# A change to a kernel

A Trainium2 kernel in raw Bass. Each change is traced through the code before it is run; then its result is given, and at the end why.

## The inputs

From the reference program:

~~~python
D_MODEL = 1024
BATCH = 1
SEQ = 256
DEPTH = 2
HEAD_DIM = 64
MIX_WIDTH = D_MODEL
DIFF_WIDTH = MIX_WIDTH // 2
MOBA_WIDTH = MIX_WIDTH - DIFF_WIDTH
DIFF_HEADS = DIFF_WIDTH // (2 * HEAD_DIM)
DIFF_V_DIM = 2 * HEAD_DIM
MOBA_HEADS = MOBA_WIDTH // HEAD_DIM
PROJ_WIDTH = 3 * DIFF_WIDTH + 3 * MOBA_WIDTH
N_BIAS_HEADS = DIFF_HEADS + MOBA_HEADS
D_FF = ((8 * D_MODEL // 3 + 127) // 128) * 128
CONV_WIDTH = 3
DIFF_Q_BLOCK = 128
MOBA_BLOCK = 256
MOBA_TOPK = 3
MOBA_Q_CHUNK = 64
REL_BUCKETS = 32
REL_MAX_EXACT = REL_BUCKETS // 2
REL_MAX_DISTANCE = 1024
NORM_EPS = 1e-6
GRID_W = 64
CTX_LEN = 256
MIX_WIDTH_2 = D_MODEL
A_HEADS = MIX_WIDTH_2 // (2 * HEAD_DIM)
A_WIDTH = A_HEADS * HEAD_DIM
DECAY_LORA = 64
ICLR_LORA = 64
GATE_LORA = 128
B_HEADS = MIX_WIDTH_2 // (2 * HEAD_DIM)
B_KV_HEADS = 2
WINDOW = 128
BLOCK = 128
C_HEADS = MIX_WIDTH_2 // (2 * HEAD_DIM)
NA_KH = 8
NA_KW = 16
NA_QC = 16
NA_KC = 32
D_HEADS = MIX_WIDTH_2 // (2 * HEAD_DIM)
D_KV_HEADS = 2
def setup_inputs(seed=0):
    out = dict(first_inputs(seed))
    for name, value in second_inputs(seed + 1).items():
        if name != "x":
            out[name + "_2"] = value
    return out
def setup_inputs(seed=0):
    import zlib
    import numpy as np
    out = dict(_drawn_inputs(seed))
    spreads = {}
    factors = {'ln_attn_g': 3.881,
     'qk_norm_g': 5.699,
     'diff_subln_g': 6.801,
     'ln_ffn_g': 4.736,
     'conv_b': 4.69,
     'g_post_mix_2': 13.652,
     'g_pre_ff_2': 11.17,
     'g_post_ff_2': 16.459,
     'a_w2_2': 22.273,
     'a_a0_2': 6.065,
     'a_gn_w_2': 24.531,
     'a_gn_b_2': 56.944,
     'b_sink_2': 45.798,
     'c_rpb_2': 10.391,
     'd_q_gain_2': 8.0,
     'd_k_gain_2': 8.0,
     'a_k_k_2': 2.757,
     'a_r_k_2': 4.145}
    for name, (base, spread) in spreads.items():
        noise = np.random.default_rng([zlib.crc32(name.encode()), seed]).standard_normal(out[name].shape)
        drawn = base * np.exp(spread * noise) if base else spread * noise
        out[name] = __import__('jax').numpy.asarray(drawn.astype(out[name].dtype))
    for name, factor in factors.items():
        out[name] = (out[name] * factor).astype(out[name].dtype)
    return out
~~~

## The kernel

This version passes the check below. Parts that the changes do not touch are left out, as marked.

~~~python
import math
from contextlib import ExitStack
import numpy as np
import concourse.bass as bass
from concourse import mybir
F32 = mybir.dt.float32
U8 = mybir.dt.uint8
ALU = mybir.AluOpType
ACT = mybir.ActivationFunctionType
AX_X = mybir.AxisListType.X
P = 128
D = 1024
KT = D // P
SEQ = 256
TT = SEQ // P
DEPTH = 2
HD = 64
REL_BUCKETS = 32
N_BIAS = 12
D_FF = 2816
FT = D_FF // P
# ... lines 22 to 27 stand in the diff
GN_EPS = 64e-5
NEG = -1e30
SCALE = HD ** -0.5
LAMBDA_INIT = [0.8 - 0.6 * math.exp(-0.3 * i) for i in range(DEPTH)]
CH = 64
NCH = 2 * SEQ // CH
DECAY = math.exp(-0.5)
RING = 5
SLOT = 4 * 512
GRID_W, NA_KH, NA_KW = 64, 8, 16
# ... lines 38 to 82 left out
def packed(parts):
    at, where = 0, {}
# ... lines 85 to 88 left out
KEEP, KEEP_AT = packed(constants()[0])
FIRST, FIRST_AT = packed(constants()[1])
MASKS, MASKS_AT = packed(constants()[2])
# ... lines 92 to 102 left out
def first_and_second_block(nc, I, consts, out):
    with ExitStack() as ctx:
        def sb(name, shape, dt=F32):
            return ctx.enter_context(nc.sbuf_tensor(name, shape, dt))
        made = {}
        def sem(name):
            if name not in made:
                made[name] = ctx.enter_context(nc.semaphore(name))
            return made[name]
        ring = sb("ring", [P, RING, SLOT])
# ... lines 113 to 116 left out
        masks = sb("masks", [P, MASKS.shape[1]], U8)
        mod = sb("mod", [P, DEPTH, 6 * KT, 2])
        mod_gain = sb("mod_gain", [P, DEPTH, 2, KT, 2])
        mod_gate = sb("mod_gate", [P, DEPTH, 2, KT, 2])
# ... lines 121 to 130 stand in the diff
        t5_scratch = nc.dram_tensor("t5_scratch", [N_BIAS, 384], F32, kind="Internal").ap()
        def const(name):
            at, n = KEEP_AT[name]
            return keep[:, at:at + n]
        def mask(name):
            at, n = MASKS_AT[name]
            return masks[:, at:at + n]
        ident, head_ones, flip64, ones = const("ident"), const("head_ones"), const("flip64"), const("ones")
        stat_at = [0]
# ... lines 140 to 146 stand in the diff
                self.at = at
            def take(self, *shape):
                n = int(np.prod(shape))
                v = arena[:, self.at:self.at + n]
                self.at += n
                assert self.at <= n_arena, self.at
                if len(shape) == 2:
                    v = v.rearrange("p (a b) -> p a b", a=shape[0])
                elif len(shape) == 3:
                    v = v.rearrange("p (a b c) -> p a b c", a=shape[0], b=shape[1])
                elif len(shape) == 4:
                    v = v.rearrange("p (a b c d) -> p a b c d", a=shape[0], b=shape[1], c=shape[2])
                return v
# ... lines 160 to 166 left out
        def col(name, i=0, n=1):
            if name == "conv_w":
                return pcol[:, 4 + i // P, i % P:i % P + n]
            g, r = param_at[name]
            return pcol[:, g, r + i:r + i + n]
        acc_at, tr_at, sc_at = {}, {}, {}
        fills = [0, 0, 0]
        def stage(key, acc=0, tr=0, sc=0):
            acc_at[key], tr_at[key], sc_at[key] = fills
            fills[0] += acc
            fills[1] += tr
            fills[2] += sc
        acc_full, tr_full, sc_full = sem("acc_full"), sem("tr_full"), sem("sc_full")
# ... lines 180 to 182 left out
        POOLS = {"acc": (banks, acc_full, acc_drained), "tr": (trs, tr_full, tr_drained), "sc": (scs, sc_full, sc_drained)}
        def bank(pool, f):
            return POOLS[pool][0][f % len(POOLS[pool][0])]
        def claim(pe, pool, f):
            b, _, drained = POOLS[pool]
            if f >= len(b):
                pe.wait_ge(drained[f % len(b)], f // len(b))
            return b[f % len(b)]
        def filled(eng, pool, f):
            b, full, _ = POOLS[pool]
            eng.wait_ge(full, f + 1)
            return b[f % len(b)]
        def drain(pool, f):
            _, _, drained = POOLS[pool]
            return drained[f % len(drained)]
        def wait_drained(eng, pool, f):
            _, _, drained = POOLS[pool]
            eng.wait_ge(drained[f % len(drained)], f // len(drained) + 1)
        chunks = []
        release = []
        chunk_at = {}
        partial = [0]
        chunk_read = sem("chunk_read")
        def plan_tok(key, w, kts, f0, blocks):
            chunk_at[key] = len(chunks)
            n = w.shape[1]
            view = w.rearrange("(k p) n -> p k n", p=P)
            for c, tts in enumerate(blocks):
                f0 += len(tts)
                for k0 in range(0, kts, 4):
                    chunks.append(view[:, k0:min(k0 + 4, kts), 512 * c:min(512 * c + 512, n)])
                    if k0 + 4 >= kts:
                        release.append((acc_full, f0))
                    else:
                        partial[0] += 1
                        release.append((chunk_read, partial[0]))
        def plan_feat(key, w, cols, fills_of):
            chunk_at[key] = len(chunks)
            view = w.rearrange("(k p) n -> p k n", p=P)
# ... lines 222 to 243 stand in the diff
            stage(("norm", key), tr=4)
        def pairs(ncols):
            return [(c, min(c + 256, ncols)) for c in range(0, ncols, 256)]
        for l in range(DEPTH):
# ... lines 248 to 262 stand in the diff
            return [acc_at[key] + min(i + 2, n) for i in range(0, n, 2)]
        plan_norm(("mix", 0, 1))
        plan_norm(("mix", 0, 0))
        stage("projA", acc=AT)
        plan_feat("projA", I["w_in_even_2"][0][:, 0:A_IN], pairs(A_IN), pair_fills("projA", AT))
        stage("projB", acc=8, tr=8)
        plan_tok("projB", I["w_in_even_2"][0][:, A_IN:A_IN + 768], KT, acc_at["projB"], [ALL] * 2)
# ... lines 270 to 276 stand in the diff
                stage(("chunk", d, s), acc=28, tr=3)
        stage("rwkv_out", acc=8, tr=8)
        stage("post_mix0", acc=4 + 8)
# ... lines 280 to 304 left out
        r1 = Region()
        t5_bias = r1.take(N_BIAS, SEQ)
        xn = r1.take(TT, D)
        at1 = r1.at
        hT = r1.take(KT, SEQ)
# ... lines 310 to 315 left out
        y1 = r1.take(TT, D)
        yT1 = r1.take(KT, SEQ)
        r1b = Region(at1 + KT * SEQ)
# ... lines 319 to 325 stand in the diff
        lrow = r0.take(520)
        lprod = r0.take(2 * DEPTH * HD)
        lsum = r0.take(8)
# ... lines 329 to 335 stand in the diff
        norm_ss = norm_ms = norm_rs = stats(2 * 16)
        norm_summed, norm_mean, norm_rstd, norm_xn = (
            sem("norm_summed"), sem("norm_mean"), sem("norm_rstd"), sem("norm_xn"))
        dve_chain = sem("dve_chain")
# ... lines 340 to 344 left out
        def norm_act(act, key, src, ready):
            n = norm_n[key]
            ready(act)
            if n:
                act.wait_ge(tr_full, tr_at[("norm", [k for k in norm_n if norm_n[k] == n - 1][0])] + 4)
# ... lines 350 to 352 left out
        def norm_pool(pool, key):
            n = norm_n[key]
            pool.wait_ge(norm_mean, n + 1)
            pool.tensor_tensor(norm_rs[:, 2 * n:2 * n + 2], norm_ms[:, 2 * n:2 * n + 2], half[:, 0:2],
                               ALU.pow).then_inc(norm_rstd, 1)
        def norm_dve(dve, key, src, ready, gain, shift, dst):
# ... lines 359 to 367 left out
            for g in range(4):
                f = tr_at[("norm", key)] + g
                ps = filled(dve, "tr", f)
                for i in range(2):
                    kt = 2 * g + i
# ... lines 373 to 375 left out
        def norm_pe(pe, key):
            n = norm_n[key]
            for g in range(4):
                f = tr_at[("norm", key)] + g
                ps = claim(pe, "tr", f)
                for i in range(2):
                    for tt in range(TT):
                        if g == 0 and i == 0:
                            pe.wait_ge(norm_xn, 2 * n + tt + 1)
                        kt = 2 * g + i
# ... lines 386 to 422 left out
        class Attention:
# ... lines 424 to 446 left out
            def turn(self, pe, u):
                pe.wait_ge(att_comb, self.base + u + 1)
                b = self.blocks(u)
                for i in range(self.tr[u + 1] - self.tr[u]):
                    ps = claim(pe, "tr", self.tr[u] + i)
                    for n, (m, kb) in enumerate(b[4 * i:4 * i + 4]):
                        ins = pe.transpose(ps[:, n * P:(n + 1) * P], self.prob[:, u % 2, m, kb * P:(kb + 1) * P], ident)
                    ins.then_inc(tr_full, 1)
# ... lines 455 to 564 left out
        def setup_act_dma(act):
# ... lines 566 to 572 left out
            for g, group in enumerate(PARAM_GROUPS):
                r = 0
                for name, n in group:
                    src = I[name]
                    letters = "abcd"[:len(src.shape)]
                    flat = src.rearrange(" ".join(letters) + " -> (" + " ".join(letters) + ")") if len(letters) > 1 else src
                    if name in HALF_ROWS:
                        for hd in range(2):
                            act.dma_start(prow[r:r + n, g, hd * HD:(hd + 1) * HD],
                                          flat.rearrange("(n c) -> n c", c=HD)).then_inc(params_landed, 16)
# ... lines 583 to 590 left out
        def setup_pool(pool):
            pool.memset(prow[:, :, :], 0.0).then_inc(params_cleared, 1)
            pool.memset(half[:, :], -0.5).then_inc(half_set, 1)
            pool.wait_ge(half_set, 1)
        def setup_pe(pe):
            pe.wait_ge(keep_landed, 32)
            pe.wait_ge(params_landed, 16 * n_param_dmas)
            for i in range(2):
                f = tr_at["params"] + i
                ps = claim(pe, "tr", f)
# ... lines 601 to 606 stand in the diff
            pe.wait_ge(rows_landed, 48)
            pe.wait_ge(first_landed, 16)
            f = acc_at["t5"]
            pe.matmul(claim(pe, "acc", f)[0:N_BIAS, 0:384], relb[0:REL_BUCKETS, :], first_const("bucket_hot")[0:REL_BUCKETS, :],
                      start=True, stop=True).then_inc(acc_full, 1)
            pe.wait_ge(t5_landed, 16)
            for i in range(N_BIAS // 2):
                ps = claim(pe, "acc", f + 1 + i)
                pe.matmul(ps[:, :], first_const("flip"), hankel[:, 2 * i:2 * i + 2, :], start=True, stop=True).then_inc(acc_full, 1)
        def setup_dve(dve):
            dve.wait_ge(keep_landed, 32)
            dve.tensor_copy(masks[:, :], mask_rows[:, :]).then_inc(masks_set, 1)
            for i in range(2):
                f = tr_at["params"] + i
# ... lines 621 to 626 stand in the diff
            link(dve, dve.tensor_tensor(prods, lam[:, :, 0, :], lam[:, :, 1, :], ALU.mult))
            dve.tensor_reduce(lsum[0:1, 0:4], prods, AX_X, ALU.add).then_inc(lam_prod, 1)
            dve.wait_ge(lam_exp, 1)
# ... lines 630 to 634 left out
            dve.tensor_copy(bcast[:, :], ps[:, 0:10]).then_inc(bcast_set, 1)
            dve.wait_ge(bcast_set, 1)
            dve.tensor_scalar(neg_sink[:, :], bcast[:, 2:10], -1.0, None, ALU.mult).then_inc(drain("acc", acc_at["bcast"]), 1)
            f = acc_at["t5"]
            dve.tensor_copy(t5_vec[0:N_BIAS, :], filled(dve, "acc", f)[0:N_BIAS, 0:384]).then_inc(drain("acc", f), 1)
            for i in range(N_BIAS // 2):
                ps = filled(dve, "acc", f + 1 + i)
# ... lines 642 to 651 stand in the diff
            act.dma_start(t5_scratch, t5_vec[0:N_BIAS, :]).then_inc(t5_stored, 16)
            act.wait_ge(t5_stored, 16)
# ... lines 654 to 700 stand in the diff
                                         ALU.add, ALU.mult)
                dve.tensor_tensor(mod_gate[:, l, w], gate, col(post, KT * l, KT).unsqueeze(2).broadcast_to([P, KT, 2]),
                                  ALU.mult).then_inc(mod_ready, 1)
        QK = {0: 0, 1: 1, 3: 2, 4: 3}
        PREV = {1: 0, 2: 1, 4: 3, 5: 4}
        qk_squared, qk_mean, qk_rstd = sem("qk_squared"), sem("qk_mean"), sem("qk_rstd")
        qk_ss = qk_ms = qk_rs = stats(8 * 8)
        def qkv_pe(pe, l):
            norm_wait(pe, ("attn", l))
            g = chunk_at[("qkv", l)]
            for cb in range(6):
                f = acc_at[("qkv", l)] + 2 * cb
                for k0 in (0, 4):
                    w = landed(pe, g)
                    g += 1
                    for tt in range(TT):
# ... lines 717 to 720 left out
                        if k0:
                            ins.then_inc(acc_full, 1)
                    if k0 == 0:
                        ins.then_inc(chunk_read, 1)
# ... lines 725 to 737 left out
        def qkv_act(act, l):
            for cb in range(6):
# ... lines 740 to 749 left out
                if cb in PREV and QK[PREV[cb]] % 2 == 1:
                    for tt in range(TT):
                        t, ps, dst = qk_turned(act, l, 2 * QK[PREV[cb]] + tt)
# ... lines 753 to 758 left out
        def qkv_dve(dve, l):
            for cb in range(6):
# ... lines 761 to 777 left out
                if cb in PREV and QK[PREV[cb]] % 2 == 0:
                    for tt in range(TT):
                        t, ps, dst = qk_turned(dve, l, 2 * QK[PREV[cb]] + tt)
# ... lines 781 to 825 left out
        def yT1_pe(pe, l, att):
# ... lines 827 to 829 left out
            for g in range(4):
                f = tr_at[("yT1", l)] + g
                ps = claim(pe, "tr", f)
                for i in range(2):
                    for tt in range(TT):
                        kt = 2 * g + i
                        ins = pe.transpose(ps[:, i * SEQ + tt * P:i * SEQ + (tt + 1) * P], y1[:, tt, kt * P:(kt + 1) * P], ident)
                ins.then_inc(tr_full, 1)
        def yT1_dve(dve, l):
            for g in range(4):
                f = tr_at[("yT1", l)] + g
                ps = filled(dve, "tr", f)
                dst = yT1[:, 2 * g:2 * g + 2, :].rearrange("p a b -> p (a b)")
# ... lines 843 to 851 left out
        def add_dve(dve, f0):
            for hf in range(2):
                for tt in range(TT):
# ... lines 855 to 857 left out
                    dve.tensor_tensor(x, x, ps[:, :], ALU.add).then_inc(drain("acc", f), 1)
        conv_scaled, conv_done, act_done, g_done = sem("conv_scaled"), sem("conv_done"), sem("act_done"), sem("g_done")
# ... lines 860 to 874 stand in the diff
            for i in range(FT + 1):
                n = FT * l + i
                if i < FT:
# ... lines 878 to 880 left out
                    for s in range(2):
                        act.activation(conv[:, i % 2, s, :], ps[:, s * SEQ:(s + 1) * SEQ], ACT.Identity,
                                       bias=col("conv_b", l * 2 * FT + s * FT + i), scale=conv_col(l, 2, i, s)).then_inc(conv_scaled, 1)
                if i >= 1:
                    wait_drained(act, "acc", acc_at[("up1", l)] + i - 1)
                    act.activation(act_g[:, (i - 1) % 2, :], conv[:, (i - 1) % 2, 0, :], ACT.Silu).then_inc(act_done, 1)
        def up1_dve(dve, l):
            for i in range(FT):
                f = acc_at[("up1", l)] + i
                dve.wait_ge(conv_scaled, 2 * (FT * l + i) + 2)
                ps = bank("acc", f)
                for j, back in ((1, 1), (0, 2)):
                    for s in range(2):
                        c = conv[:, i % 2, s, back:SEQ]
                        ins = dve.scalar_tensor_tensor(c, ps[:, s * SEQ:(s + 1) * SEQ - back], conv_col(l, j, i, s), c, ALU.mult, ALU.add)
# ... lines 896 to 901 stand in the diff
                pool.tensor_tensor(gT[:, i, :], act_g[:, i % 2, :], conv[:, i % 2, 1, :], ALU.mult).then_inc(g_done, 1)
        def down1_pe(pe, l):
            pe.wait_ge(g_done, FT * (l + 1))
# ... lines 905 to 922 left out
        r3 = Region(0)
        kk = r3.take(4, S2)
        kd_sum = r3.take(4, S2)
# ... lines 926 to 929 left out
        r3 = Region(at_rwkv)
        lc = r3.take(4, S2)
        kka = r3.take(4, S2)
# ... lines 933 to 940 left out
        nq = r3.take(4, 4, P)
        xi = r3.take(4, P)
        xiT = r3.take(4, P)
        yi = r3.take(4, P)
# ... lines 945 to 951 stand in the diff
        y_st = yT[:, 0:4, :].rearrange("p j (c v) -> p j c v", c=NCH)
        def tail(at):
            r = Region(at)
            return r.take(4, D), r.take(2, D), r.take(2, KT, P), r.at
        o_mix0, gate_mix0, diag_mix0, _ = tail(at2)
# ... lines 957 to 962 left out
        ctx_landed, lora_landed, g2_landed = sem("ctx_landed"), sem("lora_landed"), sem("g2_landed")
        near_landed = sem("near_landed")
# ... lines 965 to 969 left out
        shift_mid_set, shift_scaled, lora_in = sem("shift_mid_set"), sem("shift_scaled"), sem("lora_in")
# ... lines 971 to 1024 left out
        def dup_heads(ps, n=2):
# ... lines 1026 to 1066 left out
        def yTB_pe(pe):
            for key in ("attBl", "attBc"):
                for u in (6, 7):
                    wait_drained(pe, "sc", sc_at[key] + u)
            for tt in ALL:
# ... lines 1072 to 1075 left out
                ins.then_inc(tr_full, 1)
        def yTB_act(act):
            for tt in ALL:
# ... lines 1079 to 1122 stand in the diff
                pe.wait_ge(lora_in, 1)
            s = slice(d * 64, d * 64 + 64)
            for j in range(4):
                for i, x in enumerate((pA[s, 12, :], pA[s, 13, :])):
                    ps = claim(pe, "acc", acc_at[("prep", d)] + 2 * j + i)
                    pe.matmul(ps[:, :], lora[s, i, j * P:(j + 1) * P], x, start=True, stop=True).then_inc(acc_full, 1)
        def prep_act(act, d):
            if d:
                act.wait_ge(acc_full, acc_at[("chunk", 0, NCH - 1)] + 28)
            for j in range(4):
                if j >= 2:
                    act.wait_ge(prep_done, 4 * d + j - 1)
                for i, (x, b) in enumerate(((sig, "a_w0_2"), (iclr, "a_a0_2"))):
                    f = acc_at[("prep", d)] + 2 * j + i
                    act.activation(x[:, j % 2, :], filled(act, "acc", f)[:, :], ACT.Sigmoid, bias=col(b, 4 * d + j)).then_inc(drain("acc", f), 1)
            if d:
                act.dma_start(g2, I["a_g2_2"][0]).then_inc(g2_landed, 16)
            act.wait_ge(cum_done, d + 1)
            act.activation(f_step[:, :], l_step[:, :], ACT.Exp, scale=-DECAY).then_inc(decay_ready, 1)
        def prep_dve(dve, d):
            edge = const("scan_edge")
# ... lines 1144 to 1150 stand in the diff
                x = lc[:, j, :]
                if d == 0:
                    dve.tensor_tensor_scan(x, edge[:, 0:S2], sig[:, j % 2, :], 0.0, ALU.mult, ALU.add)
# ... lines 1154 to 1173 left out
        pe_exp, ar_done, bk_done, bd_done = sem("pe_exp"), sem("ar_done"), sem("bk_done"), sem("bd_done")
        xi_set = sem("xi_set")
# ... lines 1176 to 1310 left out
        def chunk_dve(dve, d, s):
# ... lines 1312 to 1328 left out
            wide = lambda lev, i: mask(f"{names[i]}{lev}").unsqueeze(1).broadcast_to([P, 2, P])
# ... lines 1330 to 1333 left out
            for lev in range(6):
                for g in range(2):
# ... lines 1336 to 1338 left out
                    if lev == 0:
                        dve.copy_predicated(xi[:, jj, :], wide(0, 0), two(ps, 0))
                        wait_drained(dve, "acc", F["nq"] + g)
# ... lines 1342 to 1362 left out
            else:
                ins = dve.tensor_tensor(y, y, ps, ALU.add)
            ins.then_inc(drain("acc", F["y"]), 1)
# ... lines 1366 to 1379 stand in the diff
            squares = lc[:, :, :].rearrange("p j (c v) -> p (j c) v", v=CH)
            for j in range(4):
                dve.scalar_tensor_tensor(kd_sum[:, j, :], rr[:, j, :], col("a_r_k_2", j), kd_sum[:, j, :], ALU.mult, ALU.mult).then_inc(bonus_in, 1)
# ... lines 1383 to 1387 left out
            dve.tensor_scalar(gn_var[:, :], gn_sq[:, :], 1.0 / HD, GN_EPS, ALU.mult, ALU.add).then_inc(gn_var_ready, 1)
            dve.wait_ge(gn_rstd, 1)
            dve.tensor_tensor(y_all, y_all, wide(gn_rs[:, :]), ALU.mult).then_inc(y_normed, 1)
            for j in range(4):
# ... lines 1392 to 1395 left out
                dve.tensor_tensor(lc[:, j, :], filled(dve, "acc", f)[:, :], vf[:, j, :], ALU.mult).then_inc(drain("acc", f), 1)
# ... lines 1397 to 1399 left out
                dve.tensor_tensor(a, a, filled(dve, "acc", f + 1)[:, :], ALU.mult).then_inc(drain("acc", f + 1), 1)
# ... lines 1401 to 1416 left out
        def rwkv_out_act(act):
            for j in range(4):
                for i in range(2):
                    f = tr_at["rwkv_out"] + 2 * j + i
                    ps = filled(act, "tr", f)[0:CH, :].rearrange("p (c x) -> p c x", c=4)
                    for hd in range(2):
                        h = slice(hd * HD, hd * HD + HD)
                        dst = yT[h, j, i * SEQ:(i + 1) * SEQ].rearrange("p (c t) -> p c t", c=4)
# ... lines 1425 to 1473 left out
                        dve.tensor_copy(self.o[:, t, hf * 512:(hf + 1) * 512], bank("acc", f)[:, :]).then_inc(drain("acc", f), 1)
# ... lines 1475 to 1527 left out
        o_mix1, gate_mix1, diag_mix1, _ = tail(at2)
        def near_dma(act):
# ... lines 1530 to 1534 left out
            for qt in range(2):
                for i in range(2):
                    r = 2 * qt + i
                    for h in range(8):
                        src = bass.AP(tensor=rpb.tensor, offset=(h * nd + NA_KH - 1 - r) * nc_ + NA_KW - 1 - (GRID_W - 1),
# ... lines 1540 to 1630 left out
        def yT2_pe(pe):
# ... lines 1632 to 1634 left out
            for g in range(4):
                f = tr_at["yT1_2"] + g
                ps = claim(pe, "tr", f)
                for i in range(2):
                    for tt in range(TT):
                        kt = 2 * g + i
# ... lines 1641 to 1659 left out
        def mod_norms(l, w):
            out = []
            for s in ((1, 0) if (l, w) != (1, 1) else (0,)):
# ... lines 1663 to 1666 left out
                at = SEQ if s == 0 and (l, w) != (1, 1) else 0
# ... lines 1668 to 1670 left out
        out_stored = sem("out_stored")
# ... lines 1672 to 1680 left out
        def mix_lhs(y):
            return lambda kt, tt: y[:, kt, tt * P:(tt + 1) * P]
        block = ctx.enter_context(nc.Block())
        @block.sync
# ... lines 1685 to 1694 stand in the diff
        @block.gpsimd
        def _(pool):
            setup_pool(pool)
# ... lines 1698 to 1722 left out
            for key, *_ in mod_norms(1, 1):
                norm_pool(pool, key)
            ff1.pool_rstd(pool)
# ... lines 1726 to 1737 stand in the diff
            for key, src, ready, *_ in mod_norms(0, 0):
                norm_act(act, key, src, ready)
            projA_act(act)
# ... lines 1741 to 1744 left out
            act.dma_start(lora[:, 0, :], I["a_w2_2"][0].rearrange("d l c -> (d l) c")).then_inc(lora_landed, 16)
            act.dma_start(lora[:, 1, :], I["a_a2_2"][0].rearrange("d l c -> (d l) c")).then_inc(lora_landed, 16)
# ... lines 1747 to 1768 left out
            ff1.scalar(act)
        @block.tensor
# ... lines 1771 to 1780 stand in the diff
                norm_pe(pe, ("ffn", l))
                up1_pe(pe, l)
# ... lines 1783 to 1800 left out
            for tt in (2, 3):
                wait_drained(pe, "tr", tr_at["yTB"] + tt)
# ... lines 1803 to 1829 left out
            tok_gemm(pe, "ff2_1", ff1.f0, FT2, [LAT] * 2, mix_lhs(hid))
        @block.vector
# ... lines 1832 to 1841 stand in the diff
                norm_dve(dve, ("ffn", l), h_lat, stream_ready(l, "ffn"), lambda kt: col("ln_ffn_g", KT * l + kt), None, hT)
                up1_dve(dve, l)
                add_dve(dve, acc_at[("down1", l)])
            dve.wait_ge(mod_ready, 2 * DEPTH)
# ... lines 1846 to 1878 left out
def kernel(**inputs):
# ... lines 1880 to 1888 left out
    for name, a in (("const_keep", KEEP), ("const_first", FIRST), ("const_masks", MASKS)):
        arrays[name] = a
        consts.append(nc.dram_tensor(name, a.shape, mybir.dt.from_np(a.dtype), kind="ExternalInput").ap())
# ... lines 1892 to 1895 left out
~~~

## The check

Each version is built for the chip and then run in the instruction-level simulator with its race detector on. The run must end, and the outputs must be finite and agree with the reference within bounds. A version can fail by a data race, a semaphore race, a deadlock, NaN or inf, wrong values, a read of memory that it has not written, or a refusal by the build. The simulator fills memory that was never written with NaN and refuses most reads of bytes that still belong to an earlier tile. The race detector takes semaphore waits and drains, with what follows from them, as order. Queue order serves between TensorE's matmuls and transposes, except in the row-tile case below; on another engine it does not order a compute instruction's write after an earlier compute instruction's read, whatever the distance. It also counts as data races, when nothing orders them, two engines on one PSUM bank and 32-partition quadrant, reads included; two matmuls from different row tiles of one tiling mode into one bank and quadrant; and two Pool instructions in which different Q7 cores both read or both write the same 16 partitions, the cores being counted from each operand's start partition. A wait on an engine's compute instruction covers its earlier compute instructions. Most reads of SBUF or PSUM bytes last written under another tensor's name are refused, padding included.

## Change 1, to the kernel above

~~~diff
--- before.py
+++ after.py
@@ -22,6 +22,7 @@
 D_FF2 = 4096
 FT2 = D_FF2 // P
 CONV = 3
+N_ADA = 6 * D // 256
 A_IN = 1920
 AT = A_IN // P
 EPS = 1e-6
@@ -121,10 +122,10 @@
         silu_c = sb("silu_c", [P, KT, 2])
         bcast = sb("bcast", [P, 10])
         neg_sink = sb("neg_sink", [P, 8])
-        stat = sb("stat", [P, 1250])
-        n_arena = 32520
+        stat = sb("stat", [P, 1320])
+        n_arena = 32418
         arena = sb("arena", [P, n_arena])
-        half = sb("half", [P, 8])
+        half = sb("half", [P, 4 * NCH])
         banks = [ctx.enter_context(nc.psum_tensor(f"acc{i}", [P, 512], F32)) for i in range(4)]
         trs = [ctx.enter_context(nc.psum_tensor(f"tr{i}", [P, 512], F32)) for i in range(2)]
         scs = [ctx.enter_context(nc.psum_tensor(f"sc{i}", [P, 512], F32)) for i in range(2)]
@@ -140,7 +141,7 @@
         def stats(n):
             at = stat_at[0]
             stat_at[0] += n
-            assert stat_at[0] <= 1250
+            assert stat_at[0] <= 1320
             return stat[:, at:at + n]
         class Region:
             def __init__(self, at=0):
@@ -222,22 +223,41 @@
             for (c0, c1), f in zip(cols, fills_of):
                 chunks.append(view[:, :, c0:c1])
                 release.append((acc_full, f))
+        up_chunk, ada_chunk = {}, {}
+        def ada_after(i):
+            spare = N_ADA - FT
+            return [i] if i < FT - spare else [FT - spare + 2 * (i - FT + spare) + b for b in range(2)]
+        def plan_up(l):
+            up = I["w_up"][l].rearrange("(k p) (s n) -> p k s n", p=P, s=2)
+            ada = I["w_ada_2"][l].rearrange("(k p) n -> p k n", p=P)
+            for i in range(FT):
+                up_chunk[l, i] = len(chunks)
+                chunks.append(up[:, :, :, i * P:(i + 1) * P])
+                release.append((acc_full, acc_at[("up1", l)] + i + 1))
+                for c in ada_after(i):
+                    ada_chunk[l, c] = len(chunks)
+                    chunks.append(ada[:, :, 256 * c:256 * c + 256])
+                    release.append((sc_full, sc_at[("up1", l)] + c + 1))
+        def is_up(g):
+            return len(chunks[g].shape) == 4
         def slot(g):
+            if is_up(g):
+                return ring[:, g % RING, :].rearrange("p (k s n) -> p k s n", k=KT, s=2)
             k, n = chunks[g].shape[1], chunks[g].shape[2]
             return ring[:, g % RING, 0:k * n].rearrange("p (k n) -> p k n", k=k)
         weights_landed = [sem(f"weights_landed{i}") for i in range(RING)]
         def landed(pe, g):
-            pe.wait_ge(weights_landed[g % RING], 16 * (g // RING + 1))
+            dmas = sum(2 if is_up(c) else 1 for c in range(g % RING, g + 1, RING))
+            pe.wait_ge(weights_landed[g % RING], 16 * dmas)
             return slot(g)
+        def load(sp, g):
+            dst, src = slot(g), chunks[g]
+            for d, s in [(dst[:, :, s, :], src[:, :, s, :]) for s in range(2)] if is_up(g) else [(dst, src)]:
+                sp.dma_start(d, s).then_inc(weights_landed[g % RING], 16)
         LAT = [0, 1]
         ALL = [0, 1, 2, 3]
         LATS = [2, 3]
         stage("params", tr=2)
-        stage("bcast", acc=1)
-        stage("t5", acc=1 + N_BIAS // 2)
-        for l in range(DEPTH):
-            stage(("ada", l), acc=12, tr=12)
-            plan_tok(("ada", l), I["w_ada_2"][l], KT, acc_at[("ada", l)], [[0]] * 12)
         norm_n = {}
         def plan_norm(key):
             norm_n[key] = len(norm_n)
@@ -248,15 +268,16 @@
             plan_norm(("attn", l))
             stage(("qkv", l), acc=12, tr=8)
             plan_tok(("qkv", l), I["w_in"][l], KT, acc_at[("qkv", l)], [LAT] * 6)
+            if l == 0:
+                stage("bcast", acc=1)
+                stage("t5", acc=1 + N_BIAS // 2)
             stage(("att1", l), acc=32, tr=16, sc=16)
             stage(("yT1", l), tr=4)
             stage(("out1", l), acc=4)
             plan_tok(("out1", l), I["w_out"][l], KT, acc_at[("out1", l)], [LAT] * 2)
             plan_norm(("ffn", l))
-            stage(("up1", l), acc=FT)
-            plan_feat(("up1", l), I["w_up"][l],
-                      [(o + 256 * c, o + 256 * c + 256) for c in range(FT // 2) for o in (0, D_FF)],
-                      [acc_at[("up1", l)] + 2 * c + 2 for c in range(FT // 2) for _ in range(2)])
+            stage(("up1", l), acc=FT, sc=N_ADA)
+            plan_up(l)
             stage(("down1", l), acc=4)
             plan_tok(("down1", l), I["w_down"][l], FT, acc_at[("down1", l)], [LAT] * 2)
         def pair_fills(key, n):
@@ -270,7 +291,7 @@
         stage("attBl", acc=16, tr=16, sc=8)
         stage("attBc", acc=16, tr=8, sc=8)
         stage("yTB", tr=4)
-        stage("kk", acc=4)
+        stage("kk", acc=1, tr=4)
         for d in range(2):
             stage(("prep", d), acc=8)
             for s in range(NCH):
@@ -319,7 +340,7 @@
         gT = r1b.take(FT, SEQ)
         conv = r1b.take(2, 2, SEQ)
         act_g = r1b.take(2, SEQ)
-        r0 = Region(at1)
+        r0 = Region(max(r1.at, r1b.at))
         prow = r0.take(len(PARAM_GROUPS), P)
         first = r0.take(FIRST.shape[1])
         mask_rows = r0.take(MASKS.shape[1])
@@ -329,7 +350,6 @@
         relb = r0.take(N_BIAS)
         t5_vec = r0.take(384)
         hankel = r0.take(N_BIAS, SEQ)
-        mod_row = r0.take(2, 512)
         def first_const(name):
             at, n = FIRST_AT[name]
             return first[:, at:at + n]
@@ -601,6 +621,7 @@
                 for n, g in enumerate(range(4 * i, min(4 * i + 4, len(PARAM_GROUPS)))):
                     ins = pe.transpose(ps[:, n * P:(n + 1) * P], prow[:, g, :], ident)
                 ins.then_inc(tr_full, 1)
+        def setup_bias_pe(pe):
             pe.wait_ge(bcast_row, 2)
             f = acc_at["bcast"]
             pe.matmul(claim(pe, "acc", f)[:, 0:10], ones[0:1, :], lprod[0:1, 0:10], start=True, stop=True).then_inc(acc_full, 1)
@@ -621,6 +642,7 @@
                 ps = filled(dve, "tr", f)
                 n = min(4, len(PARAM_GROUPS) - 4 * i)
                 dve.tensor_copy(pcol[:, 4 * i:4 * i + n, :], ps[:, 0:n * P].rearrange("p (a b) -> p a b", a=n)).then_inc(drain("tr", f), 1)
+        def setup_bias_dve(dve):
             dve.wait_ge(rows_landed, 48)
             lam = lrow[0:1, 0:512].rearrange("p (a two c) -> p a two c", a=4, two=2)
             prods = lprod[0:1, 0:256].rearrange("p (a c) -> p a c", a=4)
@@ -642,10 +664,9 @@
                 dve.tensor_tensor(t5_bias[:, 2 * i:2 * i + 2, :], ps[:, :].rearrange("p (a b) -> p a b", a=2),
                                   first_const("causal").unsqueeze(1).broadcast_to([P, 2, SEQ]), ALU.add)\
                    .then_inc(drain("acc", f + 1 + i), 1)
-        def setup_act(act):
+        def setup_bias_act(act):
             act.wait_ge(lam_prod, 1)
             act.activation(lsum[0:1, 4:8], lsum[0:1, 0:4], ACT.Exp).then_inc(lam_exp, 1)
-            wait_drained(act, "tr", tr_at["params"])
             act.activation(silu_c[:, :, 0], col("c_2", 0, KT), ACT.Silu)
             act.activation(silu_c[:, :, 1], col("c_ctx_2", 0, KT), ACT.Silu).then_inc(silu_ready, 1)
             wait_drained(act, "acc", acc_at["t5"])
@@ -654,47 +675,27 @@
             act.dma_start(hankel[:, :, :], bass.AP(tensor=t5_scratch.tensor, offset=0, ap=[[1, P], [384, N_BIAS], [1, SEQ]]))\
                .then_inc(t5_landed, 16)
         mod_ready = sem("mod_ready")
-        def ada_pe(pe, l):
-            if l == 0:
+        def ada_pe(pe, l, i):
+            if l == 0 and i == 0:
                 pe.wait_ge(silu_ready, 1)
-            def turn(c):
-                wait_drained(pe, "acc", acc_at[("ada", l)] + c)
-                f = tr_at[("ada", l)] + c
-                ps = claim(pe, "tr", f)
-                for i in range(4):
-                    ins = pe.transpose(ps[:, 2 * i:2 * i + 2], mod_row[0:2, c % 2, i * P:(i + 1) * P], ident[0:2, 0:2])
-                ins.then_inc(tr_full, 1)
-            g = chunk_at[("ada", l)]
-            for c in range(12):
-                f = acc_at[("ada", l)] + c
-                ps = claim(pe, "acc", f)
-                for k in range(KT):
-                    if k % 4 == 0:
-                        w = landed(pe, g)
-                        g += 1
-                    ins = pe.matmul(ps[0:2, :], silu_c[:, k, :], w[:, k % 4, :], start=(k == 0), stop=(k == KT - 1))
-                    if k == 3:
-                        ins.then_inc(chunk_read, 1)
-                ins.then_inc(acc_full, 1)
-                if c >= 1:
-                    turn(c - 1)
-            turn(11)
-        def ada_act(act, l):
-            for c in range(12):
-                f = acc_at[("ada", l)] + c
-                if 12 * l + c >= 2:
-                    act.wait_ge(tr_full, tr_at[("ada", (12 * l + c - 2) // 12)] + (12 * l + c - 2) % 12 + 1)
-                act.wait_ge(acc_full, f + 1)
-                act.activation(mod_row[0:2, c % 2, :], bank("acc", f)[0:2, :], ACT.Copy).then_inc(drain("acc", f), 1)
-        def ada_dve(dve, l):
-            for c in range(12):
-                f = tr_at[("ada", l)] + c
-                ps = filled(dve, "tr", f)
-                ins = dve.tensor_tensor(mod[:, l, 4 * c:4 * c + 4, :], ps[:, 0:8].rearrange("p (a b) -> p a b", a=4),
-                                        col("b_ada_2", 48 * l + 4 * c, 4).unsqueeze(2).broadcast_to([P, 4, 2]), ALU.add)
-                ins.then_inc(drain("tr", f), 1)
-            wait_drained(dve, "tr", tr_at[("ada", l)] + 11)
-            wait_drained(dve, "tr", tr_at[("ada", l)] + 10)
+            for c in ada_after(i):
+                w = landed(pe, ada_chunk[l, c])
+                ps = claim(pe, "sc", sc_at[("up1", l)] + c)
+                for n in range(2):
+                    for k in range(KT):
+                        ins = pe.matmul(ps[:, 2 * n:2 * n + 2], w[:, k, n * P:(n + 1) * P], silu_c[:, k, :],
+                                        start=(k == 0), stop=(k == KT - 1))
+                ins.then_inc(sc_full, 1)
+        def ada_dve(dve, l, i):
+            for c in ada_after(i):
+                f = sc_at[("up1", l)] + c
+                ps = filled(dve, "sc", f)
+                dve.tensor_tensor(mod[:, l, 2 * c:2 * c + 2, :], ps[:, 0:4].rearrange("p (a b) -> p a b", a=2),
+                                  col("b_ada_2", 6 * KT * l + 2 * c, 2).unsqueeze(2).broadcast_to([P, 2, 2]), ALU.add)\
+                   .then_inc(drain("sc", f), 1)
+        def ada_gains(dve, l):
+            for c in (N_ADA - 2, N_ADA - 1):
+                wait_drained(dve, "sc", sc_at[("up1", l)] + c)
             for w, (pre, post) in enumerate([("g_pre_mix_2", "g_post_mix_2"), ("g_pre_ff_2", "g_post_ff_2")]):
                 scale, gate = mod[:, l, (3 * w + 1) * KT:(3 * w + 2) * KT, :], mod[:, l, (3 * w + 2) * KT:(3 * w + 3) * KT, :]
                 dve.scalar_tensor_tensor(mod_gain[:, l, w], scale, 1.0, col(pre, KT * l, KT).unsqueeze(2).broadcast_to([P, KT, 2]),
@@ -860,15 +861,15 @@
         def up1_pe(pe, l):
             norm_wait(pe, ("ffn", l))
             for i in range(FT):
-                if i % 2 == 0:
-                    w = [landed(pe, chunk_at[("up1", l)] + i + s) for s in range(2)]
+                w = landed(pe, up_chunk[l, i])
                 f = acc_at[("up1", l)] + i
                 ps = claim(pe, "acc", f)
                 for s in range(2):
                     for kt in range(KT):
-                        ins = pe.matmul(ps[:, s * SEQ:(s + 1) * SEQ], w[s][:, kt, (i % 2) * P:(i % 2 + 1) * P], hT[:, kt, :],
+                        ins = pe.matmul(ps[:, s * SEQ:(s + 1) * SEQ], w[:, kt, s, :], hT[:, kt, :],
                                         start=(kt == 0), stop=(kt == KT - 1))
                 ins.then_inc(acc_full, 1)
+                ada_pe(pe, l, i)
         def conv_col(l, j, i, s):
             return col("conv_w", (l * CONV + j) * 2 * FT + s * FT + i)
         def up1_act(act, l):
@@ -896,6 +897,8 @@
                     if j:
                         link(dve, ins)
                 ins.then_inc(drain("acc", f), 1)
+                ada_dve(dve, l, i)
+            ada_gains(dve, l)
         def up1_pool(pool, l):
             for i in range(FT):
                 pool.wait_ge(act_done, FT * l + i + 1)
@@ -945,7 +948,7 @@
         g_sb = r3.take(4, CH)
         u_sb = r3.take(4, CH)
         state = r3.take(2, 4, CH)
-        s_tmp = r3.take(4, CH)
+        s_tmp = g_sb
         sig = nq[:, 0:2, :, :].rearrange("p a b c -> p a (b c)")
         iclr = nq[:, 2:4, :, :].rearrange("p a b c -> p a (b c)")
         g2 = pA[:, 12, :]
@@ -1079,44 +1082,55 @@
                 f = tr_at["yTB"] + tt
                 act.activation(yT[:, 4:8, tt * P:(tt + 1) * P], filled(act, "tr", f)[:, :].rearrange("p (a b) -> p a b", a=4),
                                ACT.Copy).then_inc(drain("tr", f), 1)
-        kk_squared, kk_clear, kk_rn, kk_done = sem("kk_squared"), sem("kk_clear"), sem("kk_rn"), sem("kk_done")
+        kk_squared, kk_rn, kk_wide, kk_done = sem("kk_squared"), sem("kk_rn"), sem("kk_wide"), sem("kk_done")
         bd_cleared = sem("bd_cleared")
         cum_done, decay_ready, prep_done = sem("cum_done"), sem("decay_ready"), sem("prep_done")
         l_mid, l_end, l_step, f_step = stats(4 * NCH), stats(4 * NCH), stats(4 * NCH), stats(4 * NCH)
+        kk_ss, kk_rs = stats(4 * 8), stats(4 * 8)
         by_chunk = lambda v: v.rearrange("p (j c) -> p j c", j=4)
         ORDER = [list(range(NCH)), [3, 2, 1, 0, 7, 6, 5, 4]]
         def kk_dve(dve):
             projA_wait(dve)
             for j in range(4):
                 dve.tensor_scalar(kk[:, j, :], kf[:, j, :], col("a_k_k_2", j), None, ALU.mult).then_inc(kk_done, 1)
+            f = acc_at["kk"]
+            dve.tensor_scalar(kk_ss[:, :], filled(dve, "acc", f)[:, 0:32], 1e-24, None, ALU.max).then_inc(drain("acc", f), 1)
+            dve.wait_ge(kk_rn, 1)
+            dve.tensor_copy(lc[:, :, :].rearrange("p a (b e) -> p (a b) e", e=HD), kk_rs[:, :].unsqueeze(2).broadcast_to([P, 32, HD]))\
+               .then_inc(kk_wide, 1)
             for j in range(4):
-                f = acc_at["kk"] + j
-                dve.tensor_scalar(kd_sum[:, j, :], filled(dve, "acc", f)[:, :], 1e-24, None, ALU.max).then_inc(drain("acc", f), 1)
-            for j in range(4):
-                dve.wait_ge(kk_rn, j + 1)
+                f = tr_at["kk"] + j
+                ps = filled(dve, "tr", f)
                 if j == 0:
                     dve.wait_ge(kk_done, 4)
-                dve.tensor_tensor(kk[:, j, :], kk[:, j, :], kd_sum[:, j, :], ALU.mult).then_inc(kk_done, 1)
+                dve.tensor_tensor(kk[:, j, :], kk[:, j, :], ps[:, :], ALU.mult).then_inc(drain("tr", f), 1)
         def kk_act(act):
             for j in range(4):
                 act.wait_ge(kk_done, j + 1)
                 act.activation(lc[:, j, :], kk[:, j, :], ACT.Square).then_inc(kk_squared, 1)
         def kk_pe(pe):
+            f = acc_at["kk"]
+            ps = claim(pe, "acc", f)
             for j in range(4):
-                f = acc_at["kk"] + j
                 pe.wait_ge(kk_squared, j + 1)
-                ps = claim(pe, "acc", f)
-                pe.matmul(ps[:, :], head_ones, lc[:, j, :], start=True, stop=True).then_inc(acc_full, 1)
+                for tt in ALL:
+                    c = 8 * tt + 2 * j
+                    ins = pe.matmul(ps[:, c:c + 2], lc[:, j, tt * P:(tt + 1) * P], head_ones[:, 0:P:HD], start=True, stop=True)
+            ins.then_inc(acc_full, 1)
+            pe.wait_ge(kk_wide, 1)
+            wide = lc[:, :, :].rearrange("p a b -> p (a b)")
+            for j in range(4):
+                ps = claim(pe, "tr", tr_at["kk"] + j)
+                for tt in ALL:
+                    c = 8 * tt + 2 * j
+                    ins = pe.transpose(ps[:, tt * P:(tt + 1) * P], wide[:, c * HD:(c + 2) * HD], ident)
+                ins.then_inc(tr_full, 1)
         def kk_pool(pool):
-            pool.wait_ge(tr_full, tr_at["yTB"] + 4)
-            pool.memset(kka[:, :, :], -0.5).then_inc(kk_clear, 1)
+            wait_drained(pool, "acc", acc_at["kk"])
+            pool.tensor_tensor(kk_rs[:, :], kk_ss[:, :], half[:, :], ALU.pow).then_inc(kk_rn, 1)
             for x in (ar_bd[:, :, :, :], bh_bd[:, :, :], kh_bd[:, :, :]):
                 pool.memset(x, 0.0).then_inc(bd_cleared, 1)
-            pool.wait_ge(kk_clear, 1)
             pool.wait_ge(bd_cleared, 3)
-            for j in range(4):
-                wait_drained(pool, "acc", acc_at["kk"] + j)
-                pool.tensor_tensor(kd_sum[:, j, :], kd_sum[:, j, :], kka[:, j, :], ALU.pow).then_inc(kk_rn, 1)
         def prep_pe(pe, d):
             if d == 0:
                 pe.wait_ge(lora_landed, 32)
@@ -1144,7 +1158,8 @@
             if d:
                 dve.wait_ge(bk_done, 4 * NCH)
             if d == 0:
-                dve.wait_ge(kk_done, 8)
+                for j in (2, 3):
+                    wait_drained(dve, "tr", tr_at["kk"] + j)
             for j in range(4):
                 for i in range(2):
                     wait_drained(dve, "acc", acc_at[("prep", d)] + 2 * j + i)
@@ -1366,14 +1381,10 @@
         gn_sum, gn_mean, gn_sq, gn_var, gn_rs = (stats(4 * NCH) for _ in range(5))
         gn_var_ready, gn_rstd, y_normed, bonus_in = sem("gn_var_ready"), sem("gn_rstd"), sem("y_normed"), sem("bonus_in")
         y_all = y_st.rearrange("p j c v -> p (j c) v")
-        half32 = nq[:, 0, 0, 0:32]
-        half_cleared = sem("half_cleared")
         def rwkv_out_pool(pool):
             pool.wait_ge(acc_full, acc_at[("chunk", 1, NCH - 1)] + 28)
-            pool.memset(half32, -0.5).then_inc(half_cleared, 1)
-            pool.wait_ge(half_cleared, 1)
             pool.wait_ge(gn_var_ready, 1)
-            pool.tensor_tensor(gn_rs[:, :], gn_var[:, :], half32, ALU.pow).then_inc(gn_rstd, 1)
+            pool.tensor_tensor(gn_rs[:, :], gn_var[:, :], half[:, :], ALU.pow).then_inc(gn_rstd, 1)
         def rwkv_out_dve(dve):
             wait_drained(dve, "acc", chunk_fills(1, NCH - 1)["y"])
             wide = lambda v: v.unsqueeze(2).broadcast_to([P, 4 * NCH, CH])
@@ -1685,10 +1696,10 @@
         def _(sp):
             sp.dma_start(h_lat[:, :, :], I["x"][0].rearrange("(t p) d -> p t d", p=P)).then_inc(x_landed, 16)
             sp.dma_start(h_ctx[:, :, :], I["ctx_2"][0].rearrange("(t p) d -> p t d", p=P)).then_inc(ctx_landed, 16)
-            for g, src in enumerate(chunks):
+            for g in range(len(chunks)):
                 if g >= RING:
                     sp.wait_ge(*release[g - RING])
-                sp.dma_start(slot(g), src).then_inc(weights_landed[g % RING], 16)
+                load(sp, g)
             ff1.updated(sp)
             sp.dma_start(out.rearrange("(t p) d -> p t d", p=P), h_lat[:, :, :]).then_inc(out_stored, 16)
             sp.wait_ge(out_stored, 16)
@@ -1726,12 +1737,11 @@
         @block.scalar
         def _(act):
             setup_act_dma(act)
-            setup_act(act)
-            for l in range(DEPTH):
-                ada_act(act, l)
             for l in range(DEPTH):
                 norm_act(act, ("attn", l), h_lat, stream_ready(l, "attn"))
                 qkv_act(act, l)
+                if l == 0:
+                    setup_bias_act(act)
                 att[("att1", l)].scalar(act, subnorm_act(act, l, att[("att1", l)]))
                 norm_act(act, ("ffn", l), h_lat, stream_ready(l, "ffn"))
                 up1_act(act, l)
@@ -1771,10 +1781,10 @@
         def _(pe):
             setup_pe(pe)
             for l in range(DEPTH):
-                ada_pe(pe, l)
-            for l in range(DEPTH):
                 norm_pe(pe, ("attn", l))
                 qkv_pe(pe, l)
+                if l == 0:
+                    setup_bias_pe(pe)
                 att[("att1", l)].tensor(pe)
                 yT1_pe(pe, l, att[("att1", l)])
                 out1_pe(pe, l)
@@ -1832,10 +1842,10 @@
         def _(dve):
             setup_dve(dve)
             for l in range(DEPTH):
-                ada_dve(dve, l)
-            for l in range(DEPTH):
                 norm_dve(dve, ("attn", l), h_lat, stream_ready(l, "attn"), lambda kt: col("ln_attn_g", KT * l + kt), None, hT)
                 qkv_dve(dve, l)
+                if l == 0:
+                    setup_bias_dve(dve)
                 att[("att1", l)].vector(dve, subnorm_dve(dve, l, att[("att1", l)]))
                 yT1_dve(dve, l)
                 add_dve(dve, acc_at[("out1", l)])
~~~

### Trace

1. The hunks, in order.
- N_ADA = 24. `stat` grows to 1320, the arena shrinks to 32418, `half` grows to 32 columns.
- `plan_up` interleaves 4-D up chunks with ada chunks; `slot`, `landed` and `load` adapt.
- The ada stages leave acc and tr; bcast and t5 move after qkv 0; up1 gains 24 sc fills.
- "kk" becomes acc=1, tr=4. `r0` starts at `max(r1.at, r1b.at)`; `mod_row` goes.
- Setup is split into setup_bias_pe, setup_bias_dve and setup_bias_act.
- ada_pe and ada_dve run inside up1; ada_gains follows.
- `s_tmp = g_sb`.
- kk is rewritten with per-token sums, `kk_ss`, `kk_rs`, `kk_wide` and four tr fills of transposes; prep waits on tr drains.
- `half32` goes. The SP loop calls `load`; the engine blocks are reordered.

2. Does `ada_after` cover every column? spare = 2. i=0 gives [0]; i=10 gives [10]; i=19 gives [19]; i=20 gives [20, 21]; i=21 gives [22, 23]. That is 24 chunks of 256, or 6144 = 6·D. Both chunk kinds hold 8·256 = 8·2·128 = 2048 words, exactly SLOT.

3. Can a landed count mismatch? An up chunk posts 32, others 16. `landed` sums over `range(g % RING, g + 1, RING)`, the same slot sequence that SP issues. Two DMAs share a semaphore, but the wait asks for their whole total, so no partial count satisfies it. The next reuse waits on `release[g - RING]`, after PE met the old total. For up i the release is acc_full at base+i+1; for ada c it is sc_full at base+c+1, raised by the last reader. PE consumes up i and then its ada chunks, the planned order, so the ring does not block itself.

4. Are the ada matmuls right? The stationary operand is `w[:, k, n*P:(n+1)*P]`, the moving one `silu_c[:, k, :]` with two columns, so the output is 128 features by 2. n=0 fills columns 0:2 and completes before n=1 starts. By the Trainium skill's PSUM page a start clears bits over the bank but not data, so the finished first group survives. c=0 gives mod rows 0,1; c=11 gives 22,23; c=23 gives 46,47. The bias uses 48·l+2c, matching. DVE has one PSUM input and one SBUF input.

5. Can the sc fills lock up? Fills are att1(0) 0..15, up1(0) 16..39, att1(1) 40..55, up1(1) 56..79. Claim 16 waits for fill 14's drain, claim 18 for 16's, which DVE gives after up1 i=0. DVE needs conv_scaled for that, and Act needs acc_full, which PE raised before the ada fill. No cycle. `Attention.base` is set in left-out lines; whether it comes from sc_at cannot be seen.

6. ada_gains reads mod freshly written by DVE. It waits for fills c=22 and 23, both parities, so the same-engine read after write has a semaphore. mod_ready reaches 4 over two layers, as the DVE wait asks.

7. Does norm_dve now read pcol too early? Params use tr 0 and 1; the first norm uses 2..5. PE's claim of fill 2 waits for fill 0's drain, and DVE's `filled` for fill 2 follows that. Named parameters lie ahead of conv_w's groups at index 4 on, so `ln_attn_g` is in the first copy. Act lost `wait_draned` on params; correction of the name: `wait_drained(act, "tr", tr_at["params"])`. Its silu reads follow `act.wait_ge(lam_prod, 1)`, a DVE increment issued after both pcol copies.

8. Is setup data still alive after qkv? prow, first, lrow, relb and hankel now start beyond r1 and r1b, so xn, hT, gT and conv miss them. `take` asserts the end against 32418; the constant widths are left out, so this sum cannot be formed.

9. Bias timing: with acc starting at 0, qkv takes 0..11, bcast 12, t5 13, bias pairs 14..19, attention 20 on. Act waits for fill 13's drain, stores, waits, reloads; PE waits t5_landed. The acc claim for 20 waits for fill 16's drain, so bias heads 0 to 5 are finished when that score arrives; later claims carry the rest. Each engine places its bias setup at the same point, after qkv and before attention.

10. kk values. c = 8tt+2j: tt=0,j=0 gives 0; tt=2,j=1 gives 18; tt=3,j=3 gives 30, filling 0..31. `head_ones[:, 0:P:HD]` takes columns 0 and 64, one per head, so rows become tokens and the two columns heads. lc is 4·512 = 2048 = 32·64, so broadcasting `kk_rs` matches; the slice `wide[:, c*HD:(c+2)*HD]` is 128 wide and its transpose restores features by tokens. Clamp and power are unchanged.

11. kk order. DVE overwrites lc after acc_full, which PE raises after reading all four squares, themselves after Act wrote them. PE then waits kk_wide. DVE scales kk after tr_full and kk_done ≥ 4. Act's reads of kk precede kk_squared, hence precede this write. prep waits for tr drains j=2,3, replacing kk_done 8, and those cover lc's readers too. kk_ss is read by Pool after the acc drain; kk_rs by DVE after kk_rn. No printed wait asks kk_done for 8 now.

12. Pool lost the yTB wait. Its new wait is the kk drain, reached through PE's kk matmuls. The tensor block waits on yTB drains for tt 2,3; kk_pe's call lies in left-out lines, but kk's fills are staged after yTB, so the drain carries the order if the call follows that stage.

13. Does anything rely on kk_rn implying cleared bd buffers? Formerly kk_rn came after `pool.wait_ge(bd_cleared, 3)`; now it comes before the memsets. If Pool fills the blocks, its retained wait closes this. If another engine does, it needs its own wait. The writers in the chunk code are left out, so this stays open without a finding.

14. `s_tmp = g_sb` merges two [P,4,64] buffers. Their chunk uses are left out; an early s_tmp write against PE's read of g_sb would race, but no printed line shows it.

15. half: the printed users take `half[:, 0:2]`, or 32 columns against kk_ss and gn_var (4·NCH = 32). The memset is behind half_set. stat grows by 70 for 64 new columns, within the assertion.

16. Weighing: no printed line produces a fault. The riskiest new access is DVE's overwrite of lc with the broadcast, closed by `filled(dve, "acc", f)` after PE's kk_squared waits. Among the unseen risks are the s_tmp alias and the bd order, both of which would be data races. The forecast is a pass, with that reservation.

Verdict before the run: it passes the check (chance of passing: 66 in 100).

### Result

The version passed the check.

## Why change 1 passed

A near version deadlocked:

~~~text
DeadlockException: Deadlock detected!
simulate(): machine quiescent with 64 timeline(s) still parked — deadlock:
  core 0 I-1175: parked on SemWait { wait: SyncWait { sync_type: semaphore, id: 100, ant_name: Some("acc_full"), wait_mode: sem_ge_imm, wait_value: Some(9), wait_reg: None }, receive_overhead_ns: 8 }
  core 0 I-11766: parked on SemWait { wait: SyncWait { sync_type: semaphore, id: 142, ant_name: Some("qk_squared"), wait_mode: sem_ge_imm, wait_value: Some(1), wait_reg: None }, receive_overhead_ns: 7 }
[cut]
~~~

From that version to this one:

~~~diff
--- before.py
+++ after.py
@@ -259,6 +259,4 @@
         LATS = [2, 3]
         stage("params", tr=2)
-        stage("bcast", acc=1)
-        stage("t5", acc=1 + N_BIAS // 2)
         norm_n = {}
         def plan_norm(key):
@@ -271,4 +269,7 @@
             stage(("qkv", l), acc=12, tr=8)
             plan_tok(("qkv", l), I["w_in"][l], KT, acc_at[("qkv", l)], [LAT] * 6)
+            if l == 0:
+                stage("bcast", acc=1)
+                stage("t5", acc=1 + N_BIAS // 2)
             stage(("att1", l), acc=32, tr=16, sc=16)
             stage(("yT1", l), tr=4)
~~~

In the code, fill numbers fix both the bank and the wait values. `claim` waits for `drained[f % len(b)]` to reach `f // len(b)`, and `filled` waits for the pool's full semaphore (`acc_full` for acc) to reach `f + 1`. A pool's fills must therefore be issued in the order in which `stage` numbers them.

Change 1 moves `setup_bias_pe`, `setup_bias_dve` and `setup_bias_act` behind layer 0's qkv. That is the easiest place to break. The `if l == 0:` block that stages "bcast" and "t5" after `stage(("qkv", l), ...)` keeps it right. qkv takes acc fills 0 to 11, bcast 12, t5 13 to 19, and attention starts at 20.

The near version staged them first: bcast 0, t5 1 to 7, qkv 8 to 19. The first acc claim on TensorE was then fill 8, which waits for bank 0's drain count to reach 2. Those drains belong to fills 0 and 4, which TensorE issues only after qkv. It stops there with `acc_full` at 0.

The message shows I-1175 parked on `acc_full` at 9, which is 8 + 1, likely the consumer of qkv's first fill. I-11766, parked on `qk_squared` at 1, is likely a follower. The cycle comes from the code; the message gives the parked waits but not TensorE's.

The trace in hindsight. The forecast was right. Step 9 decided it. It counts qkv 0 to 11, bcast 12, t5 13, pairs 14 to 19 and attention from 20, and places the bias setup "after qkv and before attention" on each engine. It does not state that the numbering must follow the issue order, and step 16 names another access as the riskiest. 

Step 7 guesses at the layout of the parameter groups. Steps 5, 8, 12, 13 and 14 meet left-out lines. The pass shows that the arena fits, and for the simulator that neither `s_tmp = g_sb` nor the earlier `kk_rn` gives a fault the check reports. A chip run is not run.

To carry over. When work using a shared, numbered PSUM pool moves to another place in the engine streams, check that its `stage` call moves to the same place, by computing the first `claim` and `filled` waits after the move.
